# A change to a kernel

A Trainium2 kernel in Tile for eight cores. Each change is traced through the code before it is run; then its result is given, and at the end why.

## The inputs

From the reference program:

~~~python
D_MODEL = 2048
BATCH = 1
SEQ = 256
DEPTH = 1
DEC_BATCH = 1
DEC_SEQ = 256
PAST_LEN = 128
HEAD_DIM = 128
NA_HEADS = 8
GQA_Q_HEADS = 8
GQA_KV_HEADS = 2
GRID_W = 64
NA_ROWS_MAX = 8
NA_COLS = 16
NA_QCOL_BLOCK = 16
NA_KCOL_BLOCK = NA_QCOL_BLOCK + NA_COLS
Q_BLOCK = 128
ROPE_THETA = 10000.0
PLE_DIM = 256
D_FF = -(-8 * D_MODEL // (3 * 256)) * 256
RMS_EPS = 1e-6
NEG_INF = -1e30
NA_WIDTH = NA_HEADS * HEAD_DIM
GQA_Q_WIDTH = GQA_Q_HEADS * HEAD_DIM
GQA_KV_WIDTH = GQA_KV_HEADS * HEAD_DIM
IN_COLS = 3 * NA_WIDTH + GQA_Q_WIDTH + 2 * GQA_KV_WIDTH + 2 * D_MODEL
kernel_name = "hybrid_natten_gqa_sandwich_encoder"
_drawn_inputs = setup_float32
def setup_float32(seed: int = 0) -> dict:
    key = jax.random.key(0)
    ks = jax.random.split(key, 24)
    f32 = jnp.float32
    def w(k, shape, fan_in):
        return jax.random.normal(k, shape, f32) * fan_in ** -0.5
    def gain(k, shape):
        return 1.0 + 0.1 * jax.random.normal(k, shape, f32)
    return {
        "x_prompt": jax.random.normal(ks[0], (BATCH, SEQ, D_MODEL), f32),
        "x_sample": jax.random.normal(ks[1], (DEC_BATCH, DEC_SEQ, D_MODEL), f32),
        "p_prompt": jax.random.normal(ks[2], (DEPTH, BATCH, SEQ, PLE_DIM), f32),
        "p_sample": jax.random.normal(ks[3], (DEPTH, DEC_BATCH, DEC_SEQ, PLE_DIM), f32),
        "g_pre_mix": gain(ks[4], (DEPTH, D_MODEL)),
        "w_in": w(ks[5], (DEPTH, D_MODEL, IN_COLS), D_MODEL),
        "rpb": 0.1 * jax.random.normal(ks[6], (DEPTH, NA_HEADS, 2 * NA_ROWS_MAX - 1, 2 * NA_COLS - 1), f32),
        "g_q": gain(ks[7], (DEPTH, HEAD_DIM)),
        "g_k": gain(ks[8], (DEPTH, HEAD_DIM)),
        "w_branch_a": w(ks[9], (DEPTH, NA_WIDTH, D_MODEL), NA_WIDTH),
        "w_branch_b": w(ks[10], (DEPTH, GQA_Q_WIDTH, D_MODEL), GQA_Q_WIDTH),
        "w_out": w(ks[11], (DEPTH, D_MODEL, D_MODEL), D_MODEL),
        "g_post_mix": gain(ks[12], (DEPTH, D_MODEL)),
        "g_pre_ffn": gain(ks[13], (DEPTH, D_MODEL)),
        "w_ffn_in": w(ks[14], (DEPTH, D_MODEL, 2 * D_FF), D_MODEL),
        "w_ffn_out": w(ks[15], (DEPTH, D_FF, D_MODEL), D_FF),
        "g_post_ffn": gain(ks[16], (DEPTH, D_MODEL)),
        "w_ple": w(ks[17], (DEPTH, PLE_DIM, D_MODEL), PLE_DIM),
        "w_ple_gate": w(ks[18], (DEPTH, D_MODEL, D_MODEL), D_MODEL),
        "g_ple": gain(ks[19], (DEPTH, D_MODEL)),
    }
def setup_float32(seed=0):
    import zlib
    import numpy as np
    out = dict(_drawn_inputs(seed))
    spreads = {}
    factors = {}
    for name, (base, spread) in spreads.items():
        noise = np.random.default_rng([zlib.crc32(name.encode()), seed]).standard_normal(out[name].shape)
        drawn = base * np.exp(spread * noise) if base else spread * noise
        out[name] = __import__('jax').numpy.asarray(drawn.astype(out[name].dtype))
    for name, factor in factors.items():
        out[name] = (out[name] * factor).astype(out[name].dtype)
    return out
def setup_inputs():
    return {k: jnp.asarray(v).astype(jnp.bfloat16) for k, v in setup_float32(0).items()}
~~~

## The kernel

This version passes the check below. Parts that the changes do not touch are left out, as marked.

~~~python
import math
from contextlib import ExitStack
import ml_dtypes
import numpy as np
from concourse import mybir
import concourse.bass as bass
A = mybir.AluOpType
F = mybir.ActivationFunctionType
AX = mybir.AxisListType
BF = mybir.dt.bfloat16
F32 = mybir.dt.float32
G = [list(range(8))]
D = 2048
# ... lines 14 to 21 left out
def rope_tables():
# ... lines 23 to 29 left out
    return np.concatenate(cos + sin, axis=1).astype(np.float32)
# ... lines 31 to 35 left out
def kernel(tc, ins, outs):
    nc = tc.nc
    pid = nc.partition_id()
    V, S, P, T = nc.vector, nc.scalar, nc.gpsimd, nc.tensor
# ... lines 40 to 42 left out
    c_big = nc.inline_tensor(np.concatenate([np.eye(128, dtype=np.float32), na_mask(), rt[0:128], rt[128:256]], axis=1),
# ... lines 44 to 46 left out
    with (
        tc.sbuf_pool(name="wp", bufs=1) as wp,
        tc.sbuf_pool(name="cp", bufs=1) as cp,
        tc.tile_pool(name="dr", bufs=1, space=bass.MemoryType.DRAM) as dr,
        tc.psum_pool(name="pmm", bufs=3) as pmm,
        tc.psum_pool(name="patt", bufs=2) as patt,
        tc.psum_pool(name="ptr", bufs=2) as ptr,
        tc.psum_pool(name="pst", bufs=1) as pst,
    ):
        es = ExitStack()
        tp = ep = es.enter_context(tc.sbuf_pool(name="ep", bufs=2))
        def mm():
            return pmm.tile([128, 2, 256], F32, name="mm")
        chain = []
        def wload(out, in_, depth=4, after=None):
            i = nc.sync.dma_start(out=out, in_=in_)
            if len(chain) >= depth:
                tc.add_manual_dep(i.ins, chain[-depth].ins.name, SYNC, reason="throttle")
            if after is not None:
                tc.add_manual_dep(i.ins, after.ins.name, SYNC, reason="throttle")
            chain.append(i)
# ... lines 68 to 70 left out
        S.dma_start(out=grow[0:16, :], in_=ins["g_pre_mix"][0].rearrange("(k p) -> k p", p=128))
        S.dma_start(out=grow[16:32, :], in_=ins["g_pre_ffn"][0].rearrange("(k p) -> k p", p=128))
        idf = cp.tile([128, 128], F32, name="idf")
        P.dma_start(out=idf[:], in_=c_idf[:, :])
        grow2 = cp.tile([4, 128], BF, name="grow2")
        P.dma_start(out=grow2[0:2, :], in_=ins["g_post_mix"][0].rearrange("(k p) -> k p", p=128))
        P.dma_start(out=grow2[2:4, :], in_=ins["g_post_ffn"][0].rearrange("(k p) -> k p", p=128))
        z = ep.tile([7, 128], BF, name="z", bufs=1)
        V.memset(z[:], 0.0)
        def bc_load(name, src, n):
            t = cp.tile([128, n], BF, name=name)
            a = src[0:1, :]
            P.dma_start(out=t[:], in_=bass.AP(a.tensor, a.offset, [[0, 128], [1, n]]))
            return t
        xin = (ins["x_prompt"][0], ins["x_sample"][0])
        xtok = []
        for s in range(2):
            xt_ = wp.tile([128, 2, D], BF, name=f"xtok{s}", tag="ag", bufs=3)
            xtok.append(xt_)
# ... lines 90 to 92 left out
        wi = ins["w_in"][0]
        def wsl(c0, n):
            return wi[:, bass.ds(c0, n)].rearrange("(k p) n -> p k n", p=128)
# ... lines 96 to 99 left out
        kvh = pid // 4
        quart = pid % 4
        xload(0)
        wload(wg[:, 0:8, 0:256], wsl(pid * 256 + 4608, 256)[:, 0:8, :])
        wload(wg[:, 8:16, 0:256], wsl(pid * 256 + 4608, 256)[:, 8:16, :])
# ... lines 105 to 107 left out
        wload(wqkv[:, :, 0:128], wsl(pid * 128, 128))
        wload(wqkv[:, :, 128:256], wsl(pid * 128 + 1024, 128))
        wload(wqkv[:, :, 256:384], wsl(pid * 128 + 2048, 128))
        wload(wqkv[:, :, 384:512], wsl(pid * 128 + 3072, 128))
        for k in range(0, 16, 8):
            wload(wg[:, k:k + 8, 256:512], wsl(pid * 256 + 6656, 256)[:, k:k + 8, :])
        wpl = wp.tile([128, 2, 256], BF, name="wpl")
        wload(wpl[:], ins["w_ple"][0].rearrange("(k p) n -> p k n", p=128))
        r1 = wp.tile([128, 32, 256], BF, name="r1", tag="r1")
        wba, wo = r1[:, 0:16, :], r1[:, 16:32, :]
        wload(wba[:, 0:8, :], ins["w_branch_a"][0].rearrange("(k p) n -> p k n", p=128))
        wload(wba[:, 8:16, :], ins["w_branch_b"][0].rearrange("(k p) n -> p k n", p=128))
        wor = ins["w_out"][0].rearrange("(k p) n -> p k n", p=128)
        for k in range(0, 16, 8):
            wload(wo[:, k:k + 8, :], wor[:, k:k + 8, :])
        wf = wp.tile([128, 16, 1408], BF, name="wf")
        wfi = ins["w_ffn_in"][0]
        wload(wf[:, :, 704:768], wfi[:, bass.ds(pid * 704 + 5632 + 640, 64)].rearrange("(k p) n -> p k n", p=128), 3)
        for k in range(0, 16, 2):
            for dst, c0, n in ((0, 0, 704), (768, 5632, 640)):
                wload(wf[:, k:k + 2, dst:dst + n],
                      wfi[k * 128:(k + 2) * 128, bass.ds(pid * 704 + c0, n)].rearrange("(k p) n -> p k n", p=128), 3)
        c2 = wp.tile([128, 16384], BF, name="c2", tag="c1")
        wpg = c2[:, 11264:15360].rearrange("p (k n) -> p k n", k=16)
        fB = c2[:, 0:11264].rearrange("p (k n) -> p k n", k=44)
        wpgr = ins["w_ple_gate"][0].rearrange("(k p) n -> p k n", p=128)
        for k in range(0, 16, 4):
            wload(wpg[:, k:k + 4, :], wpgr[:, k:k + 4, :], 2)
        wfo = wp.tile([128, 44, 256], BF, name="wfo", tag="r1")
        def wfo_load(after):
            wfov = ins["w_ffn_out"][0].rearrange("(r f) n -> r f n", f=704)
            for j in range(5):
                for h in range(2):
                    wload(wfo[:, j * 8 + 4 * h:j * 8 + 4 * h + 4, :],
                          wfov[4 * h:4 * h + 4, j * 128:(j + 1) * 128, :].rearrange("r p n -> p r n"), 2, after)
            wrest = wfov[:, 640:704, :].rearrange("(m two) p n -> two p m n", two=2)
            for h in range(2):
                wload(wfo[64 * h:64 * h + 64, 40:44, :], wrest[h], 2, after)
        P.dma_start(out=z[:, 48:79], in_=ins["rpb"][0].rearrange("h a b -> (h a) b")[bass.ds(pid * 15 + 4, 7), :])
        ropek = ep.tile([128, 1, 256], F32, name="ropek", bufs=1)
        P.dma_start(out=ropek[:, 0, :], in_=c_rope[bass.ds((pid % 2) * 128, 128), :])
        gk = bc_load("gk", ins["g_k"], 128)
        gq = bc_load("gq", ins["g_q"], 128)
        cb = ep.tile([128, 576], F32, name="cb", bufs=1)
# ... lines 152 to 155 left out
        P.dma_start(out=rep[:], in_=z[:].rearrange("p (o f) -> p o f", o=1).to_broadcast([7, 64, 128]))
        gple = bc_load("gple", ins["g_ple"], 256)
        ones = cp.tile([128, 1], BF, name="ones")
        V.memset(ones[:], 1.0)
        mh = cp.tile([128, 2], F32, name="mh")
        P.memset(mh[:], -0.5)
        gT = cp.tile([128, 36], F32, name="gT")
        gpm = cp.tile([128, 2], F32, name="gpm")
        pg = ptr.tile([128, 1024], BF, name="tr")
        T.transpose(pg[:, 0:32], grow[:], idb[0:32, 0:32])
        V.tensor_copy(gT[:, 0:32], pg[:, 0:32])
        def post_gains():
            pg = ptr.tile([128, 1024], BF, name="tr")
            T.transpose(pg[:, 0:4], grow2[:], idb[0:4, 0:4])
            V.tensor_copy(gT[:, 32:36], pg[:, 0:4])
            V.tensor_scalar(out=gpm[:], in0=gT[:, 32:34], scalar1=0.5, scalar2=None, op0=A.mult)
        def rstd(dst, ss, n, scale):
            m = tp.tile([128, 2], F32, name="rs_m")
            V.tensor_scalar(out=m[:, 0:n], in0=ss, scalar1=scale, scalar2=EPS, op0=A.mult, op1=A.add)
            return P.tensor_tensor(out=dst, in0=m[:, 0:n], in1=mh[:, 0:n], op=A.pow)
        def bcast(r, name, dt=F32):
            ps = pst.tile([128, 256], F32, name="st")
            for t in range(2):
                T.matmul(ps[:, t * 128:(t + 1) * 128], r[:, t:t + 1].to_broadcast([128, 128]), idf[:], start=True, stop=True)
            o = tp.tile([128, 256], dt, name=name)
            V.tensor_copy(o[:], ps[:])
            return o
        es2 = ExitStack()
        es2.enter_context(tc.manual_schedule(engines={mybir.EngineType.PE, mybir.EngineType.DVE, mybir.EngineType.Activation}))
        xT = wp.tile([128, 16, 512], BF, name="xT")
        rs0 = cp.tile([128, 4], F32, name="rs0")
        rb0 = [None, None]
        def x_sq(s):
            ss4 = tp.tile([128, 2, 2], F32, name="ss4")
            for t in range(2):
                for h in range(2):
                    junk = tp.tile([128, D // 2], BF, name="junk", bufs=1)
                    S.activation(out=junk[:], in_=xtok[s][:, t, h * 1024:(h + 1) * 1024], func=F.Square,
                                 accum_out=ss4[:, h, t:t + 1])
            return ss4
        def x_stage(s, ss4):
            for t in range(2):
                for h in range(2):
                    ps = ptr.tile([128, 8, 128], BF, name="tr")
                    for k in range(8):
                        kk = h * 8 + k
                        T.transpose(ps[:, k, :], xtok[s][:, t, kk * 128:(kk + 1) * 128], idb[:])
                    c = slice((2 * s + t) * 128, (2 * s + t + 1) * 128)
                    V.tensor_tensor(out=xgT[:, h * 8:h * 8 + 8, c], in0=ps[:],
                                    in1=gT[:, h * 8:h * 8 + 8].rearrange("p (k o) -> p k o", o=1).to_broadcast([128, 8, 128]),
                                    op=A.mult)
                    S.copy(xT[:, h * 8:h * 8 + 8, c], ps[:])
            ss = tp.tile([128, 2], F32, name="ssx")
            V.tensor_tensor(out=ss[:], in0=ss4[:, 0, :], in1=ss4[:, 1, :], op=A.add)
            return rstd(rs0[:, 2 * s:2 * s + 2], ss[:], 2, 1.0 / D)
        def rbc(s):
            o = ep.tile([128, 256], F32, name=f"rb0_{s}", bufs=1)
            ps = pst.tile([128, 256], F32, name="st")
            for t in range(2):
                T.matmul(ps[:, t * 128:(t + 1) * 128], rs0[:, 2 * s + t:2 * s + t + 1].to_broadcast([128, 128]), idf[:],
# ... lines 216 to 219 left out
        def b2(ap):
            return ap.rearrange("p (o f) -> p o f", o=1).to_broadcast([128, 2, 256])
        def gate_mm(ps, gi, s, c):
            for k in range(16):
                T.matmul(ps[:, c, :], wg[:, k, gi * 256 + c * 128:gi * 256 + (c + 1) * 128],
                         xgT[:, k, s * 256:(s + 1) * 256], start=(k == 0), stop=(k == 15))
        def gate_fin(ps, gi, s):
            t_ = tp.tile([128, 2, 256], BF, name="gtmp")
            V.tensor_tensor(out=t_[:], in0=ps[:], in1=b2(rb0[s][:]), op=A.mult)
            S.activation(out=tg[:, gi, :, s * 256:(s + 1) * 256], in_=t_[:], func=F.Tanh, scale=0.5)
        ss4 = x_sq(0)
        x_stage(0, ss4)
        ga0 = mm()
# ... lines 233 to 238 left out
        ga1 = mm()
# ... lines 240 to 244 left out
        def rope_tab(tab, g, n):
            C, Sn = tab[:, :, 0:128], tab[:, :, 128:256]
            gb = g[:].rearrange("p (o f) -> p o f", o=1).to_broadcast([128, n, 128])
            P.tensor_tensor(out=C, in0=C, in1=gb, op=A.mult)
            for t in range(n):
                sv = Sn[:, t, :].rearrange("p (a b c) -> p a b c", a=2, b=2)
                gv = g[:].rearrange("p (a b c) -> p a b c", a=2, b=2)
                for b in range(2):
                    P.tensor_tensor(out=sv[:, :, b, :], in0=sv[:, :, b, :], in1=gv[:, :, 1 - b, :], op=A.mult)
            return C, Sn
        def norm_rope(src, n, r, C, Sn, out):
            ss = tp.tile([128, 2], F32, name="ssq")
            jk = tp.tile([128, 128], BF, name="jk")
            for t in range(n):
                S.activation(out=jk[:], in_=src[:, t, :], func=F.Square, scale=r[:, t:t + 1], accum_out=ss[:, t:t + 1])
            t1 = tp.tile([128, 2, 128], F32, name="rt1", bufs=1)
            t2 = tp.tile([128, 2, 128], F32, name="rt2", bufs=1)
            V.tensor_tensor(out=t1[:, 0:n], in0=src, in1=C, op=A.mult)
            fac = tp.tile([128, 2], F32, name="fac")
            rstd(fac[:, 0:n], ss[:, 0:n], n, 1.0 / 128)
            for t in range(n):
# ... lines 266 to 268 left out
                for b in range(2):
                    V.tensor_tensor(out=ov[:, :, b, :], in0=iv[:, :, 1 - b, :], in1=sv[:, :, b, :], op=A.mult)
            V.tensor_tensor(out=t1[:, 0:n], in0=t1[:, 0:n], in1=t2[:, 0:n], op=A.add)
            V.tensor_tensor(out=fac[:, 0:n], in0=fac[:, 0:n], in1=r, op=A.mult)
            for t in range(n):
                V.tensor_scalar(out=out[:, t, :], in0=t1[:, t, :], scalar1=fac[:, t:t + 1], scalar2=None, op0=A.mult)
        Ck, Sk = rope_tab(ropek, gk, 1)
        Cq, Sq = rope_tab(rope, gq, 2)
        with tc.issue_after(pow_b.ins):
            bt = ep.tile([128, 2, 256], BF, name="bt", bufs=1)
            for h in range(2):
                for t in range(2):
                    src = bass.AP(rep.tensor, rep[:].offset + (3 - 2 * t - h) * 8192 + 63, [[127, 64], [8192, 4], [1, 64]])
                    P.dma_start(out=bt[64 * h:64 * h + 64, t, :].rearrange("p (a b) -> p a b", a=4), in_=src)
            ptok = ep.tile([128, 4, 256], BF, name="ptok", tag="junk", bufs=1)
            for s, n in enumerate(("p_prompt", "p_sample")):
                P.dma_start(out=ptok[:, 2 * s:2 * s + 2, :], in_=ins[n][0, 0].rearrange("(t p) f -> p t f", p=128))
        xsel = ep.tile([128, 16, 128], BF, name="xsel", tag="x4k", bufs=1)
        V.tensor_copy(xsel[:], xgT[:, :, bass.ds(quart * 128, 128)])
        rsel = ep.tile([128, 1], F32, name="rsel", bufs=1)
        V.tensor_copy(rsel[:], rs0[:, bass.ds(quart, 1)])
        pkv = mm()
        for k in range(16):
            T.matmul(pkv[:, 0, :], xsel[:, k, :], wqkv[:, k, 512:768], start=(k == 0), stop=(k == 15))
        kvp = ep.tile([128, 2, 128], BF, name="kvp", bufs=1)
        kn = ep.tile([128, 1, 128], BF, name="kn", bufs=1)
        S.mul(kvp[:, 1, :], pkv[:, 0, 128:256], rsel[:])
        norm_rope(pkv[:, 0:1, 0:128], 1, rsel[:], Ck, Sk, kn)
        qk = ep.tile([128, 2, 2, 256], BF, name="qk", bufs=1)
        def qk_proj(s):
            ps = mm()
            for i in range(2):
                for k in range(16):
                    T.matmul(ps[:, i, :], wqkv[:, k, i * 128:(i + 1) * 128], xgT[:, k, s * 256:(s + 1) * 256],
                             start=(k == 0), stop=(k == 15))
            V.tensor_tensor(out=qk[:, s, :, :], in0=ps[:], in1=b2(rb0[s][:]), op=A.mult)
        qk_proj(0)
        pk = ptr.tile([128, 1024], BF, name="tr")
        T.transpose(pk[:, 0:128], kn[:, 0, :], idb[:])
        V.tensor_copy(kvp[:, 0, :], pk[:, 0:128])
        kvall = ep.tile([128, 8, 2, 128], BF, name="kvall", tag="x4k", bufs=1)
        with tc.collective(replica_groups=G, shared_outs=[kvall[:]], sems=1, stream="K") as cc:
            inc = cc.remote_dma_broadcast_einops(kvall[:], kvp[:], remote_sem=cc.sems[0], repeat="R p a f -> S p R a f")
            cc.wait_inc(cc.sems[0], inc, acquire=[kvall[:]])
        kvs = ep.tile([128, 4, 2, 128], BF, name="kvs", bufs=1)
        va = ep.tile([128, 4, 128], BF, name="va", bufs=1)
        qn = ep.tile([128, 4, 128], BF, name="qn", bufs=1)
        qbT = ep.tile([128, 2, 256], BF, name="qbT", bufs=1)
        def vq(s):
            ps = mm()
            for t in range(2):
                tt = 2 * s + t
                for k in range(16):
                    T.matmul(ps[:, t, :], xgT[:, k, tt * 128:(tt + 1) * 128], wqkv[:, k, 256:512],
                             start=(k == 0), stop=(k == 15))
            return ps
        def vq_fin(ps, s):
            for t in range(2):
                S.mul(va[:, 2 * s + t, :], ps[:, t, 0:128], rs0[:, 2 * s + t:2 * s + t + 1])
            norm_rope(ps[:, :, 128:256], 2, rs0[:, 2 * s:2 * s + 2], Cq, Sq, qn[:, 2 * s:2 * s + 2, :])
        def qtr(s):
            pq = ptr.tile([128, 1024], BF, name="tr")
            for t in range(2):
                T.transpose(pq[:, t * 128:(t + 1) * 128], qn[:, 2 * s + t, :], idb[:])
            V.tensor_copy(qbT[:, s, :], pq[:, 0:256])
        biasm = ep.tile([128, 2, 256], F32, name="biasm", bufs=1)
        def scores(s, kind):
            ps = patt.tile([128, 2, 256], F32, name="att")
            for t in range(2):
                if kind == 0:
                    lhs, rhs = qk[:, s, 0, t * 128:(t + 1) * 128], qk[:, s, 1, :]
                else:
                    lhs, rhs = qbT[:, s, t * 128:(t + 1) * 128], kvs[:, 2 * s:2 * s + 2, 0, :]
                T.matmul(ps[:, t, :], lhs, rhs, start=True, stop=True)
            mx = tp.tile([128, 2], F32, name="mx")
            nm = tp.tile([128, 2], F32, name="nm")
            if kind == 0:
                sc = tp.tile([128, 2, 256], F32, name="f512")
                V.scalar_tensor_tensor(out=sc[:], in0=ps[:], scalar=SCALE, in1=biasm[:], op0=A.mult, op1=A.add)
# ... lines 348 to 350 left out
            V.reduce_max(mx[:], src[:], axis=AX.X)
            V.tensor_scalar(out=nm[:], in0=mx[:], scalar1=-es_, scalar2=None, op0=A.mult)
            pe = tp.tile([128, 2, 256], BF, name="pe")
            sm = tp.tile([128, 2], F32, name="sm")
            for t in range(2):
                S.activation(out=pe[:, t, :], in_=src[:, t, :], func=F.Exp, bias=nm[:, t:t + 1], scale=es_,
                             accum_out=sm[:, t:t + 1])
            return pe, sm
        def norm_p(st):
            pe, sm = st
            V.reciprocal(sm[:], sm[:])
            for t in range(2):
                V.tensor_scalar(out=pe[:, t, :], in0=pe[:, t, :], scalar1=sm[:, t:t + 1], scalar2=None, op0=A.mult)
        def p_tr(st):
            pe = st[0]
            pt = ptr.tile([128, 1024], BF, name="tr")
            for kt in range(2):
                for t in range(2):
                    T.transpose(pt[:, kt * 256 + t * 128:kt * 256 + (t + 1) * 128], pe[:, t, kt * 128:(kt + 1) * 128], idb[:])
            pT = tp.tile([128, 2, 256], BF, name="pT")
            V.tensor_copy(pT[:].rearrange("p a b -> p (a b)"), pt[:, 0:512])
            return pT
        STR = ("A", "B")
        def agtile(name):
            return wp.tile([128, 8, 2, 256], BF, name=name, tag="ag", bufs=3)
        atall = [agtile("atall0"), agtile("atall1")]
        def pv(s, kind, pT):
            po = patt.tile([128, 2, 256], F32, name="att")
            for kt in range(2):
                v = va[:, 2 * s + kt, :] if kind == 0 else kvs[:, 2 * s + kt, 1, :]
                T.matmul(po[:, 0, :], v, pT[:, kt, :], start=(kt == 0), stop=(kt == 1))
            at = tp.tile([128, 256], BF, name="at")
            S.copy(at[:], po[:, 0, :])
            full = atall[s]
            with tc.collective(replica_groups=G, shared_outs=[full[:, :, kind, :]], sems=1, stream=f"at{s}{kind}") as cc:
                inc = cc.remote_dma_broadcast_einops(full[:, :, kind, :], at[:], remote_sem=cc.sems[0],
                                                     repeat="R p f -> S p R f")
                cc.wait_inc(cc.sems[0], inc, acquire=[full[:, :, kind, :]])
        eT = cp.tile([128, 4, 256], BF, name="eT")
        def e_mm(s):
            pp = ptr.tile([128, 2, 512], BF, name="tr")
            for t in range(2):
                for k in range(2):
                    T.transpose(pp[:, k, t * 128:(t + 1) * 128], ptok[:, 2 * s + t, k * 128:(k + 1) * 128], idb[:])
            pT2 = tp.tile([128, 2, 256], BF, name="pT")
            V.tensor_copy(pT2[:], pp[:, :, 0:256])
            return pT2
        def e_fin(s, pT2):
            ps = mm()
            for t in range(2):
                for k in range(2):
                    T.matmul(ps[:, t, :], pT2[:, k, t * 128:(t + 1) * 128], wpl[:, k, :], start=(k == 0), stop=(k == 1))
            S.copy(eT[:, 2 * s:2 * s + 2, :], ps[:])
        qk_proj(1)
        V.tensor_tensor(out=biasm[:].rearrange("p a (b c) -> p (a b) c", c=64),
                        in0=bt[:].rearrange("p a (b c) -> p (a b) c", c=64),
                        in1=mask.rearrange("p (o c) -> p o c", o=1).to_broadcast([128, 8, 64]), op=A.add)
        na = [scores(0, 0), None]
        vps = vq(0)
        norm_p(na[0])
        na[1] = scores(1, 0)
        vq_fin(vps, 0)
        vps = vq(1)
        norm_p(na[1])
        pT = p_tr(na[0])
        vq_fin(vps, 1)
        gb = mm()
        gate_mm(gb, 1, 0, 0)
        pv(0, 0, pT)
        qtr(0)
        pT = p_tr(na[1])
        V.tensor_copy(kvs[:], kvall[:, bass.ds(kvh * 4, 4), :, :])
        gate_mm(gb, 1, 0, 1)
        pv(1, 0, pT)
        qtr(1)
        gq0 = scores(0, 1)
        norm_p(gq0)
        gate_fin(gb, 1, 0)
        gb = mm()
        gate_mm(gb, 1, 1, 0)
        gq1 = scores(1, 1)
        pT = p_tr(gq0)
        norm_p(gq1)
        pe0 = e_mm(0)
        pv(0, 1, pT)
        gate_mm(gb, 1, 1, 1)
        pT = p_tr(gq1)
        e_fin(0, pe0)
        pv(1, 1, pT)
        gate_fin(gb, 1, 1)
        pe1 = e_mm(1)
        e_fin(1, pe1)
        es2.close()
        def allgather(dst, src, s):
            with tc.collective(replica_groups=G, shared_outs=[dst[:]], sems=1, stream=STR[s]) as cc:
                inc = cc.remote_dma_broadcast_einops(dst[:], src[:], remote_sem=cc.sems[0], repeat="R p a f -> S p R a f")
                cc.wait_inc(cc.sems[0], inc, acquire=[dst[:]])
# ... lines 448 to 460 stand in the diff
                                 start=(r == 0), stop=(r == 7))
                u = tp.tile([128, 2, 256], F32, name="f512")
# ... lines 463 to 534 stand in the diff
            fall.append(fa)
            fl = tp.tile([128, 5, 256], BF, name="fl", bufs=1)
# ... lines 537 to 623 stand in the diff
~~~

## The check

Each version is built for the chip and then run in the instruction-level simulator with its race detector on. The run must end, and the outputs must be finite and agree with the reference within bounds. A version can fail by a data race, a semaphore race, a deadlock, NaN or inf, wrong values, a read of memory that it has not written, or a refusal by the build. The simulator fills memory that was never written with NaN and refuses most reads of bytes that still belong to an earlier tile. Tile gives a tile its slot at its first write; tiles of one tag take their slots in the order in which the code first writes them, while other ready work may be reordered; a deadlock over slots is found when the kernel is built.

## Change 1, to the kernel above

~~~diff
--- before.py
+++ after.py
@@ -448,13 +448,30 @@
         es.close()
         tp = lp = es.enter_context(tc.sbuf_pool(name="lp", bufs=2, reuse_waits="tile"))
         hloc = lp.tile([128, 2, 512], F32, name="hloc", bufs=1)
-        V.tensor_copy(hloc[:], xT[:, bass.ds(pid * 2, 2), :])
+        es3 = ExitStack()
+        es3.enter_context(tc.manual_schedule(engines={mybir.EngineType.PE, mybir.EngineType.DVE, mybir.EngineType.Activation}))
+        mmc = [0]
+        def mm5():
+            mmc[0] += 1
+            if mmc[0] % 5 in (2, 4):
+                return patt.tile([128, 2, 256], F32, name="att")
+            return mm()
+        def hook(hooks, key):
+            if key in hooks:
+                hooks[key]()
+        def scale_wf(eng, k):
+            if eng is S:
+                S.mul(wf[:, k, :], wf[:, k, :], gT[:, 16 + k:17 + k])
+            else:
+                V.tensor_scalar(out=wf[:, k, :], in0=wf[:, k, :], scalar1=gT[:, 16 + k:17 + k], scalar2=None, op0=A.mult)
         mall = []
+        for k in range(6, 16):
+            scale_wf(S, k)
         for s in range(2):
             ts = slice(s * 256, (s + 1) * 256)
             ps2 = []
             for br in range(2):
-                ps = mm()
+                ps = mm5()
                 for c in range(2):
                     for r in range(8):
                         T.matmul(ps[:, c, :], wba[:, br * 8 + r, c * 128:(c + 1) * 128], atall[s][:, r, br, :],
@@ -463,72 +480,105 @@
                 V.scalar_tensor_tensor(out=u[:], in0=tg[:, br, :, ts], scalar=1.0, in1=ps[:], op0=A.add, op1=A.mult)
                 ps2.append(u)
             m2 = tp.tile([128, 2, 256], BF, name="m2")
-            last_m2 = V.tensor_tensor(out=m2[:], in0=ps2[0][:], in1=ps2[1][:], op=A.add)
+            V.tensor_tensor(out=m2[:], in0=ps2[0][:], in1=ps2[1][:], op=A.add)
             full = agtile(f"mall{s}")
             mall.append(full)
             allgather(full, m2, s)
-        def stat(sq, s, name):
-            ps = pst.tile([128, 256], F32, name="st")
-            for t in range(2):
-                for c in range(2):
-                    T.matmul(ps[:, t:t + 1], sq[:, c, t * 128:(t + 1) * 128], ones[:], start=(c == 0), stop=(c == 1))
-            o = tp.tile([128, 2], F32, name="stl")
-            V.tensor_copy(o[:], ps[:, 0:2])
-            return stat_x(o, s, 1.0 / D)
-        def stat_x(o, s, scale):
-            rec = tp.tile([128, 8, 2], F32, name="strec", bufs=3)
-            with tc.collective(replica_groups=G, shared_outs=[rec[:]], sems=1, stream="s" + STR[s]) as cc:
-                inc = cc.remote_dma_broadcast_einops(rec[:], o[:], remote_sem=cc.sems[0], repeat="R p f -> S p R f")
-                cc.wait_inc(cc.sems[0], inc, acquire=[rec[:]])
-            sm = tp.tile([128, 2], F32, name="stsum")
-            V.reduce_sum(sm[:], rec[:].rearrange("p r t -> p t r"), axis=AX.X)
-            r = tp.tile([128, 2], F32, name="str")
-            rstd(r[:], sm[:], 2, scale)
-            return r
+            for k in ((0, 1, 2, 3), (4, 5))[s]:
+                scale_wf(V, k)
+        V.tensor_copy(hloc[:], xT[:, bass.ds(pid * 2, 2), :])
         def bk(ap, n):
             return ap.rearrange("p (o f) -> p o f", o=1).to_broadcast([128, n, 256])
-        def sandwich(ps, s, gcol, sqs, first):
-            ts = slice(s * 256, (s + 1) * 256)
-            yg = tp.tile([128, 2, 256], F32, name="yg")
-            pay = tp.tile([128, 2, 256], BF, name="pay")
+        class Stat:
+            def __init__(self, s, name, scale=1.0 / D):
+                self.s, self.name, self.scale = s, name, scale
+            def mm(self, sq):
+                ps = pst.tile([128, 256], F32, name="st")
+                for t in range(2):
+                    for c in range(2):
+                        T.matmul(ps[:, t:t + 1], sq[:, c, t * 128:(t + 1) * 128], ones[:], start=(c == 0), stop=(c == 1))
+                o = tp.tile([128, 2], F32, name="stl")
+                V.tensor_copy(o[:], ps[:, 0:2])
+                self.send(o)
+            def send(self, o):
+                self.rec = tp.tile([128, 8, 2], F32, name="strec", bufs=4)
+                with tc.collective(replica_groups=G, shared_outs=[self.rec[:]], sems=1, stream="s" + STR[self.s]) as cc:
+                    inc = cc.remote_dma_broadcast_einops(self.rec[:], o[:], remote_sem=cc.sems[0], repeat="R p f -> S p R f")
+                    cc.wait_inc(cc.sems[0], inc, acquire=[self.rec[:]])
+            def red(self):
+                sm = tp.tile([128, 2], F32, name="stsum")
+                V.reduce_sum(sm[:], self.rec[:].rearrange("p r t -> p t r"), axis=AX.X)
+                self.r = tp.tile([128, 2], F32, name="str")
+                rstd(self.r[:], sm[:], 2, self.scale)
+            def bc(self):
+                ps = ptr.tile([128, 512], F32, name="tr")[:, 0:256]
+                for t in range(2):
+                    T.matmul(ps[:, t * 128:(t + 1) * 128], self.r[:, t:t + 1].to_broadcast([128, 128]), idf[:],
+                             start=True, stop=True)
+                return ps
+        class Sandwich:
+            def __init__(self, ps, s, gcol, sqs, name):
+                self.s = s
+                self.yg = tp.tile([128, 2, 256], F32, name="yg")
+                pay = tp.tile([128, 2, 256], BF, name="pay")
+                self.sq = tp.tile([128, 2, 256], BF, name="sq")
+                S.activation(out=self.sq[:], in_=ps[:], func=F.Square, scale=sqs)
+                for c in range(2):
+                    V.tensor_scalar(out=pay[:, c, :], in0=ps[:, c, :], scalar1=gcol[:, c:c + 1], scalar2=None, op0=A.mult)
+                for c in range(2):
+                    S.mul(self.yg[:, c, :], ps[:, c, :], gcol[:, c:c + 1])
+                self.pay, self.name = pay, name
+                self.st = Stat(s, name)
+            def stat_mm(self):
+                self.st.mm(self.sq)
+                self.full = agtile(f"{self.name}all{self.s}")
+                allgather(self.full, self.pay, self.s)
+            def red(self):
+                self.st.red()
+            def bc(self):
+                self.ps = self.st.bc()
+                self.rbb = tp.tile([128, 256], BF, name="rbb")
+                V.tensor_copy(self.rbb[:], self.ps)
+            def chunk(self, k0, n):
+                ts = slice(self.s * 256, (self.s + 1) * 256)
+                fv = self.full[:].rearrange("p r c f -> p (r c) f")[:, k0:k0 + n, :]
+                V.tensor_tensor(out=fv, in0=fv, in1=bk(self.rbb[:], n), op=A.mult)
+                V.tensor_tensor(out=xT[:, k0:k0 + n, ts], in0=xT[:, k0:k0 + n, ts], in1=fv, op=A.add)
+            def local(self):
+                ts = slice(self.s * 256, (self.s + 1) * 256)
+                V.tensor_tensor(out=self.yg[:], in0=self.yg[:], in1=bk(self.ps, 2), op=A.mult)
+                self.last = V.tensor_tensor(out=hloc[:, :, ts], in0=hloc[:, :, ts], in1=self.yg[:], op=A.add)
+        def sq_h(s):
             sq = tp.tile([128, 2, 256], BF, name="sq")
-            for c in range(2):
-                V.tensor_scalar(out=pay[:, c, :], in0=ps[:, c, :], scalar1=gcol[:, c:c + 1], scalar2=None, op0=A.mult)
-            S.activation(out=sq[:], in_=ps[:], func=F.Square, scale=sqs)
-            for c in range(2):
-                S.mul(yg[:, c, :], ps[:, c, :], gcol[:, c:c + 1])
-            full = agtile(f"{'mix' if first else 'y'}all{s}")
-            allgather(full, pay, s)
-            r = stat(sq, s, "r")
-            rb = bcast(r, "rbf")
-            rbb = tp.tile([128, 256], BF, name="rbb")
-            V.tensor_copy(rbb[:], rb[:])
-            fv = full[:].rearrange("p r c f -> p (r c) f")
-            for q in range(4):
-                V.tensor_tensor(out=fv[:, 4 * q:4 * q + 4, :], in0=fv[:, 4 * q:4 * q + 4, :], in1=bk(rbb[:], 4), op=A.mult)
-                V.tensor_tensor(out=xT[:, 4 * q:4 * q + 4, ts], in0=xT[:, 4 * q:4 * q + 4, ts], in1=fv[:, 4 * q:4 * q + 4, :],
-                                op=A.add)
-            V.tensor_tensor(out=yg[:], in0=yg[:], in1=bk(rb[:], 2), op=A.mult)
-            return V.tensor_tensor(out=hloc[:, :, ts], in0=hloc[:, :, ts], in1=yg[:], op=A.add)
-        with tc.issue_after(last_m2.ins):
-            for k in range(16):
-                V.tensor_scalar(out=wf[:, k, :], in0=wf[:, k, :], scalar1=gT[:, 16 + k:17 + k], scalar2=None, op0=A.mult)
-        r2b = []
-        for s in range(2):
-            ts = slice(s * 256, (s + 1) * 256)
-            ps = mm()
+            S.activation(out=sq[:], in_=hloc[:, :, s * 256:(s + 1) * 256], func=F.Square)
+            return sq
+        def wout(s, hooks):
+            ps = mm5()
             for c in range(2):
                 for k in range(16):
+                    hook(hooks, (c, k))
                     T.matmul(ps[:, c, :], wo[:, k, c * 128:(c + 1) * 128], mall[s][:, k // 2, k % 2, :],
                              start=(k == 0), stop=(k == 15))
-            last_h = sandwich(ps, s, gpm, 0.5, True)
-            sq = tp.tile([128, 2, 256], BF, name="sq")
-            S.activation(out=sq[:], in_=hloc[:, :, ts], func=F.Square)
-            r = stat(sq, s, "r2")
-            r2b.append(bcast(r, "r2b"))
-        wfo_load(last_h)
-        fall, frest = [], []
-        for s in range(2):
+            return ps
+        sa = Sandwich(wout(0, {}), 0, gpm, 0.5, "mix")
+        sb = Sandwich(wout(1, {(0, 8): sa.stat_mm}), 1, gpm, 0.5, "mix")
+        sb.stat_mm()
+        sa.red()
+        sa.bc()
+        sa.chunk(0, 2)
+        sa.chunk(2, 2)
+        sa.local()
+        wfo_load(sa.last)
+        sqa = sq_h(0)
+        sa.chunk(4, 4)
+        r2 = [Stat(0, "r2"), Stat(1, "r2")]
+        r2b = [None, None]
+        def r2_bc(s):
+            ps = r2[s].bc()
+            r2b[s] = tp.tile([128, 256], F32, name="r2b")
+            V.tensor_copy(r2b[s][:], ps)
+        fall = []
+        def ffn_in(s, hooks):
             ts = slice(s * 256, (s + 1) * 256)
             fa = fB if s else wp.tile([128, 44, 256], BF, name="fall0", tag="wq_fa")[:]
             fr = tp.tile([64, 8, 256], BF, name="fr", bufs=1)
@@ -537,87 +587,149 @@
             fs = tp.tile([64, 256], BF, name="fs", bufs=1)
             def lhs(gu, j, k):
                 return wf[:, k, gu * 768 + j * 128:gu * 768 + (j + 1) * 128]
-            def evac(psg, psu, dst, n):
+            def evac(j, psg, psu, dst, n):
                 gs = tp.tile([128, 256], BF, name="gs")
                 V.tensor_tensor(out=gs[0:n], in0=psg, in1=r2b[s][0:n], op=A.mult)
                 sl = tp.tile([128, 256], BF, name="sl")
                 S.activation(out=sl[0:n], in_=gs[0:n], func=F.Silu)
-                V.tensor_tensor(out=gs[0:n], in0=sl[0:n], in1=r2b[s][0:n], op=A.mult)
-                V.tensor_tensor(out=dst, in0=psu, in1=gs[0:n], op=A.mult)
-            with tc.collective(replica_groups=G, shared_outs=[fa, fr[:]], sems=6, stream=STR[s]) as cc:
-                def send(j):
-                    if j < 5:
-                        d, sr = fa[:, j * 8:(j + 1) * 8, :], fl[:, j, :]
-                    else:
-                        d, sr = fr[:], fs[:]
-                    inc = cc.remote_dma_broadcast_einops(d, sr, remote_sem=cc.sems[j], repeat="R p f -> S p R f")
-                    cc.wait_inc(cc.sems[j], inc, acquire=[d])
-                pss = [mm(), mm()]
-                for k in range(16):
-                    for j in range(2):
-                        for gu in range(2):
-                            T.matmul(pss[j][:, gu, :], lhs(gu, j, k), xT[:, k, ts], start=(k == 0 and gu == 0), stop=(k == 15),
-                                     skip_group_check=True)
+                V.tensor_tensor(out=gs[0:n], in0=psu, in1=r2b[s][0:n], op=A.mult)
+                V.tensor_tensor(out=dst, in0=sl[0:n], in1=gs[0:n], op=A.mult)
+                if j < 5:
+                    d, sr = fa[:, j * 8:(j + 1) * 8, :], fl[:, j, :]
+                else:
+                    d, sr = fr[:], fs[:]
+                with tc.collective(replica_groups=G, shared_outs=[d], sems=1, stream=f"f{s}{j % 2}") as cc:
+                    inc = cc.remote_dma_broadcast_einops(d, sr, remote_sem=cc.sems[0], repeat="R p f -> S p R f")
+                    cc.wait_inc(cc.sems[0], inc, acquire=[d])
+            pss = [mm5(), mm5()]
+            for k in range(16):
+                hook(hooks, ("k", k))
                 for j in range(2):
-                    evac(pss[j][:, 0, :], pss[j][:, 1, :], fl[:, j, :], 128)
-                    send(j)
-                for j in range(2, 5):
-                    ps = mm()
                     for gu in range(2):
-                        for k in range(16):
-                            T.matmul(ps[:, gu, :], lhs(gu, j, k), xT[:, k, ts], start=(k == 0), stop=(k == 15))
-                    evac(ps[:, 0, :], ps[:, 1, :], fl[:, j, :], 128)
-                    send(j)
-                ps = mm()
-                for k in range(16):
-                    T.matmul(ps[:, 0, :], wf[:, k, 640:768], xT[:, k, ts],
-                             start=(k == 0), stop=(k == 15))
-                evac(ps[0:64, 0, :], ps[64:128, 0, :], fs[:], 64)
-                send(5)
+                        T.matmul(pss[j][:, gu, :], lhs(gu, j, k), xT[:, k, ts], start=(k == 0 and gu == 0), stop=(k == 15),
+                                 skip_group_check=True)
+            hook(hooks, "pair")
+            for j in range(2, 5):
+                ps = mm5()
+                pss.append(ps)
+                for gu in range(2):
+                    for k in range(16):
+                        T.matmul(ps[:, gu, :], lhs(gu, j, k), xT[:, k, ts], start=(k == 0), stop=(k == 15))
+                    hook(hooks, (j, gu))
+                if j == 2:
+                    for jj in range(2):
+                        evac(jj, pss[jj][:, 0, :], pss[jj][:, 1, :], fl[:, jj, :], 128)
+                        hook(hooks, ("e", jj))
+                evac(j, ps[:, 0, :], ps[:, 1, :], fl[:, j, :], 128)
+                hook(hooks, ("e", j))
+            ps = mm5()
+            for k in range(16):
+                T.matmul(ps[:, 0, :], wf[:, k, 640:768], xT[:, k, ts], start=(k == 0), stop=(k == 15))
+            evac(5, ps[0:64, 0, :], ps[64:128, 0, :], fs[:], 64)
+            hook(hooks, "end")
             frv = fr[:].rearrange("p (m two) f -> p two m f", two=2)
-            for h in range(2):
-                V.tensor_copy(fa[64 * h:64 * h + 64, 40:44, :], frv[:, h, :, :])
-        h2t = []
-        for s in range(2):
-            ps = mm()
+            def rest():
+                for h in range(2):
+                    V.tensor_copy(fa[64 * h:64 * h + 64, 40:44, :], frv[:, h, :, :])
+            return rest
+        def h_k8():
+            sa.chunk(8, 4)
+            r2[0].mm(sqa)
+            sa.chunk(12, 4)
+            sb.red()
+        def h_pair():
+            sb.bc()
+            r2[0].red()
+        def h_j3():
+            r2[1].mm(sq_h(1))
+        hooks = {("k", 8): h_k8, "pair": h_pair, (2, 0): lambda: r2_bc(0),
+                 ("e", 0): lambda: sb.local(), ("e", 1): lambda: (sb.chunk(0, 4), sb.chunk(4, 4)),
+                 (3, 0): h_j3, ("e", 2): lambda: (sb.chunk(8, 4), sb.chunk(12, 4)),
+                 ("e", 3): lambda: r2[1].red(), "end": lambda: r2_bc(1)}
+        rest0 = ffn_in(0, hooks)
+        rest1 = ffn_in(1, {("e", 1): rest0})
+        def ffn_out(s, hooks):
+            ps = mm5()
             for kt in range(44):
+                hook(hooks, kt)
                 for c in range(2):
                     T.matmul(ps[:, c, :], wfo[:, kt, c * 128:(c + 1) * 128], fall[s][:, kt, :],
                              start=(kt == 0 and c == 0), stop=(kt == 43), skip_group_check=True)
-            sandwich(ps, s, gT[:, 34:36], 1.0, False)
-        for s in range(2):
-            ts = slice(s * 256, (s + 1) * 256)
-            ps = mm()
-            for k in range(16):
-                for t in range(2):
-                    T.matmul(ps[:, t, :], xT[:, k, s * 256 + t * 128:s * 256 + (t + 1) * 128], wpg[:, k, :],
-                             start=(k == 0 and t == 0), stop=(k == 15), skip_group_check=True)
-            ph = patt.tile([128, 2, 256], F32, name="att")
-            for t in range(2):
-                for c in range(2):
-                    T.transpose(ph[:, t, c * 128:(c + 1) * 128], hloc[:, c, s * 256 + t * 128:s * 256 + (t + 1) * 128], idf[:])
-            ht = tp.tile([128, 2, 256], F32, name="f512")
-            S.copy(ht[:], ph[:])
-            th = tp.tile([128, 2, 256], BF, name="th", tag="pay")
-            S.activation(out=th[:], in_=ps[:], func=F.Tanh, scale=0.5)
-            z2 = tp.tile([128, 2, 256], F32, name="yg")
-            V.scalar_tensor_tensor(out=z2[:], in0=th[:], scalar=1.0, in1=eT[:, 2 * s:2 * s + 2, :], op0=A.add, op1=A.mult)
-            o = tp.tile([128, 2], F32, name="stl")
-            for t in range(2):
-                jk = tp.tile([128, 256], BF, name="jk2", tag="sl")
-                S.activation(out=jk[:], in_=z2[:, t, :], func=F.Square, scale=0.5, accum_out=o[:, t:t + 1])
-            V.scalar_tensor_tensor(out=z2[:], in0=z2[:], scalar=0.5, in1=bk(gple[:], 2), op0=A.mult, op1=A.mult)
-            r = stat_x(o, s, 1.0 / D)
-            of = tp.tile([128, 2, 256], BF, name="of", tag="m2")
-            for t in range(2):
-                V.scalar_tensor_tensor(out=of[:, t, :], in0=z2[:, t, :], scalar=r[:, t:t + 1], in1=ht[:, t, :],
-                                       op0=A.mult, op1=A.add)
-            full = agtile(f"oall{s}")
-            fo = full[:].rearrange("p r c f -> p (r c f)").rearrange("p (t r f) -> p t r f", t=2, r=8)
-            with tc.collective(replica_groups=G, shared_outs=[full[:]], sems=2, stream=STR[s]) as cc:
-                for t in range(2):
-                    inc = cc.remote_dma_broadcast_einops(fo[:, t], of[:, t, :], remote_sem=cc.sems[t], repeat="R p f -> S p R f")
-                    cc.wait_inc(cc.sems[t], inc, acquire=[fo[:, t]])
-            for t in range(2):
-                nc.sync.dma_start(out=outs[s][0, t * 128:(t + 1) * 128, :].rearrange("p (r f) -> p r f", r=8), in_=fo[:, t])
+            return ps
+        ya = Sandwich(ffn_out(0, {40: rest1}), 0, gT[:, 34:36], 1.0, "y")
+        def h_y():
+            ya.bc()
+            for k in range(0, 16, 4):
+                ya.chunk(k, 4)
+            ya.local()
+        yb = Sandwich(ffn_out(1, {6: ya.stat_mm, 24: ya.red, 36: h_y}), 1, gT[:, 34:36], 1.0, "y")
+        yb.stat_mm()
+        class Ple:
+            def __init__(self, s):
+                self.s = s
+                self.ps = mm()
+            def mm(self, k0, n):
+                s = self.s
+                for k in range(k0, k0 + n):
+                    for t in range(2):
+                        T.matmul(self.ps[:, t, :], xT[:, k, s * 256 + t * 128:s * 256 + (t + 1) * 128], wpg[:, k, :],
+                                 start=(k == 0 and t == 0), stop=(k == 15), skip_group_check=True)
+            def z(self):
+                s = self.s
+                th = tp.tile([128, 2, 256], BF, name="th", tag="pay")
+                z2 = tp.tile([128, 2, 256], F32, name="z2", tag="yg")
+                o = tp.tile([128, 2], F32, name="stl")
+                for t in range(2):
+                    S.activation(out=th[:, t, :], in_=self.ps[:, t, :], func=F.Tanh, scale=0.5)
+                for t in range(2):
+                    V.scalar_tensor_tensor(out=z2[:, t, :], in0=th[:, t, :], scalar=1.0, in1=eT[:, 2 * s + t, :],
+                                           op0=A.add, op1=A.mult)
+                for t in range(2):
+                    jk = tp.tile([128, 256], BF, name="jk2", tag="sl")
+                    S.activation(out=jk[:], in_=z2[:, t, :], func=F.Square, scale=0.5, accum_out=o[:, t:t + 1])
+                self.st = Stat(s, "ple")
+                self.st.send(o)
+                V.scalar_tensor_tensor(out=z2[:], in0=z2[:], scalar=0.5, in1=bk(gple[:], 2), op0=A.mult, op1=A.mult)
+                self.z2 = z2
+            def h(self):
+                s = self.s
+                ph = patt.tile([128, 2, 256], F32, name="att")
+                for t in range(2):
+                    for c in range(2):
+                        T.transpose(ph[:, t, c * 128:(c + 1) * 128], hloc[:, c, s * 256 + t * 128:s * 256 + (t + 1) * 128], idf[:])
+                self.ht = tp.tile([128, 2, 256], F32, name="f512")
+                S.copy(self.ht[:], ph[:])
+            def out(self):
+                s = self.s
+                r = self.st.r
+                of = tp.tile([128, 2, 256], BF, name="of", tag="m2")
+                full = agtile(f"oall{s}")
+                fo = full[:].rearrange("p r c f -> p (r c f)").rearrange("p (t r f) -> p t r f", t=2, r=8)
+                for t in range(2):
+                    V.scalar_tensor_tensor(out=of[:, t, :], in0=self.z2[:, t, :], scalar=r[:, t:t + 1], in1=self.ht[:, t, :],
+                                           op0=A.mult, op1=A.add)
+                with tc.collective(replica_groups=G, shared_outs=[full[:]], sems=2, stream=STR[s]) as cc:
+                    for t in range(2):
+                        inc = cc.remote_dma_broadcast_einops(fo[:, t], of[:, t, :], remote_sem=cc.sems[t], repeat="R p f -> S p R f")
+                        cc.wait_inc(cc.sems[t], inc, acquire=[fo[:, t]])
+                for t in range(2):
+                    nc.sync.dma_start(out=outs[s][0, t * 128:(t + 1) * 128, :].rearrange("p (r f) -> p r f", r=8), in_=fo[:, t])
+        pa = Ple(0)
+        pa.mm(0, 16)
+        pa.h()
+        pa.z()
+        yb.red()
+        yb.bc()
+        pb = Ple(1)
+        for k0, n in ((0, 2), (2, 2), (4, 4), (8, 4), (12, 4)):
+            yb.chunk(k0, n)
+            pb.mm(k0, n)
+        yb.local()
+        pb.h()
+        pa.st.red()
+        pa.out()
+        pb.z()
+        pb.st.red()
+        pb.out()
+        es3.close()
         es.close()
~~~

### Trace

1. Hunks in order.
 - hloc copy moved below the mix loop. `es3` opens a manual schedule for PE, DVE and Activation. `mm5` splits PSUM tiles between `pmm` (3) and `patt` (2). `scale_wf` runs on S for k 6 to 15 and on V for k 0 to 5.
 - `stat`/`sandwich` become classes `Stat` and `Sandwich`. `strec` goes from bufs 3 to 4. The broadcast uses a `tr` bank instead of `st`.
 - `wout`, `r2_bc`, and the order of chunks change. `wfo_load` now follows `sa.last`.
 - `ffn_in` gets hooks, reordered evacuation, and one collective per j on streams `f{s}{j % 2}`. `rest` is deferred.
 - `ffn_out` gets hooks. `Ple` splits the tail, with tags `pay`, `yg`, `sl`, `m2`.

2. Moved hloc copy. `V.tensor_copy(hloc[:], xT[:, bass.ds(pid * 2, 2), :])` must see xT before any residual add. The first writer of xT after it is `sa.chunk(0, 2)`, which comes later in the code. The first reader of hloc is `sa.local()`. The copy still precedes both.

3. wf scaling. Every k is scaled exactly once: S takes 6..15, V takes (0,1,2,3) at s=0 and (4,5) at s=1, both in the mix loop. The first matmul on wf is in `ffn_in(0)`. Does S block a cycle? It waits for the wf loads, which wait only on the earlier throttle chain and not on the new S work. Operands are bf16 SBUF in and out with a `[128,1]` F32 scale, legal on ACT.

4. In-order engines make PSUM slots the main deadlock risk. `mmc % 5 in (2, 4)` picks patt. Numbering the calls: mix #1–#4, wout #5, #6, ffn_in(0) #7–#12, ffn_in(1) #13–#18, ffn_out #19, #20.
 - pmm order: #1, #3, #5, #6, #8, #10, #11, #13, #15, #16, #18, #20, pa, pb. With three slots #6 needs #1's readers, #10 needs #5's, #11 needs #6's, #13 needs #8's (evac 1 of s=0), #15 needs #10's (evac 3), #18 needs #13's (evac 0 of s=1), #20 needs #15's, pa needs #16's, pb needs #18's.
 - patt order: #2, #4, #7, #9, #12, #14, #17, #19, pa.h, pb.h. #12 needs #7's evac 0, emitted during j=2. #14 needs #9's evac 2. #19 needs #14's.
 Each reader is written before the matmul needing its slot. The delayed evacuation of pair 0/1 until after the j=2 matmuls holds #7, #8, #9 together; #9 uses the patt slot of #4, long drained. No cycle here.

5. `tr` tiles, two slots, 512 fp32 = 2048 bytes, one bank each. Order: sa, sb, r2[0], r2[1], ya, yb. sa.ps lives until `sa.local()`, before `ffn_in(0)`. sb.ps is opened at "pair" and read by `sb.local` at ("e",0). Between them r2_bc(0) at (2,0) takes sa's freed slot. r2_bc(1) at "end" takes r2[0]'s slot, freed by its copy at (2,0). `yb.bc` waits r2[1]'s copy. Two live at most, so the count suffices. Total banks stay 3+2+2+1 = 8.

6. Hook order against data.
 - `ffn_in(0)` k=0..7 reads xT chunks 0–7, updated by `sa.chunk(0,2)`, `(2,2)`, `(4,4)` beforehand. At k=8 the hook emits `(8,4)` and `(12,4)` before the k=8 matmul. k=15 is covered.
 - r2b[0]: r2[0].mm at k=8, red at "pair", bc at (2,0), first use in evac 0 after both j=2 halves. It exists by then.
 - `h_j3` squares `hloc[:, :, 256:512]`; `sb.local` ran at ("e",0) inside j=2, earlier than (3,0).
 - xT for s=1: chunks at e0..e2, the last being `sb.chunk(12, 4)` at ("e",2), before `ffn_in(1)`. r2b[1]: red at ("e",3), bc at "end".
 All values are the updated ones, not stale.

7. Single-buffer tiles `fr`, `fl`, `fs`. Does `ffn_in(1)` block on `fr`? Its second fr is written by the j=5 collective; rest0, the reader of the first, is emitted at ("e",1), earlier. Second `fl` write (evac 0, s=1) waits for the s=0 sends, all issued before and none depending on s=1 work. `rest1` at kt=40 of `ffn_out(0)` precedes `ffn_out(1)`, whose kt=40 reads those blocks; rest0 precedes `ffn_out(0)`. The `fr` question is closed by `ffn_in(1, {("e", 1): rest0})`.

8. Rotating SBUF tags.
 - `ag` (3): mix0 needs atall1's readers (mix loop), mix1 needs mall0's (`wout(0)`), y0 needs mall1's (`wout(1)`), y1 needs all sa chunks, oall0 the sb chunks, oall1 the ya chunks. All earlier.
 - `yg` (2): sa, sb, ya, yb, pa.z2, pb.z2. ya needs sa.local; yb needs sb.local; pa.z2 needs ya.local in `h_y`; pb.z2 needs `yb.local()`, called before `pb.z()`.
 - `sq` (2): sqa needs sa.sq's matmuls, inside `wout(1)`; sq_h(1) needs `sb.stat_mm()`.
 - `str` (2): r2[0].red needs sa.bc; r2[1].red needs sb.bc at "pair"; pa.red needs ya.bc; pb.red needs yb.bc.
 - `strec` (4): y0 reuses mix0, reduced by `sa.red()`.
 None waits on something later in the same queue.

9. Does wfo, sharing `r1` with wba and wo, overwrite wo too early? `wfo_load(sa.last)` is written after both wouts, and the slot is released only after every accessor of r1, so the earlier trigger (s=0 instead of s=1) opens no race.

10. Arithmetic and operands. evac: silu(g·r)·(u·r) is the same product as before, regrouped. gs is rewritten after Silu reads it, an ACT-to-DVE hazard that Tile tracks. For j=5 `psu` starts at PSUM partition 64 with `r2b[s][0:64]` at SBUF 0. The Trainium skill's vector page restricts two SBUF inputs from different quadrants; here only one is in SBUF. `local` multiplies SBUF yg by PSUM `self.ps`, a single PSUM tensor input, which that skill's PSUM page allows.

11. Accumulation groups. The Trainium skill's PSUM page says a `first_mm` clears its whole bank on the written quadrants. Hooks put foreign matmuls between accumulating ones: `sa.stat_mm` at (0,8) writes `st`, `h_k8` writes `st`, `ya.stat_mm` at kt=6 writes `st`, `ya.bc` writes `tr`. Those are other banks than the open group. The pair keeps `start=(k == 0 and gu == 0)`, clearing once per bank.

12. Collectives. Each j now has its own block with one semaphore; j=0,2,4 share stream f{s}0 and j=1,3,5 f{s}1, each with its own `d` and wait. This is serial reuse of a stream, the form `sA` has in mix, r2, y, ple. Stream accounting inside the builder is not printed; no printed line shows two waits mixed. Space: `strec` grows by one 64-byte tile before padding, while the `rbf` fp32 pair is gone.

13. Names. `mm()` inside `Ple.__init__` resolves to the enclosing function, not to the method, because class scope is not searched. `tp` is already lp. `last_m2` and `bcast` have no remaining users here.

14. Weighing: no fault is met. The riskiest new dependency is the strict order with single-buffer `fr` and delayed pair evacuation, closed by `{("e", 1): rest0}` and by patt supplying #9. The remaining doubt is the builder's handling of the added streams. A pass is expected.

Verdict before the run: it passes the check (chance of passing: 77 in 100).

### Result

The version passed the check.

## Why change 1 passed

A near version deadlocked:

~~~text
concourse.bass_interp.DeadlockException: Deadlock detected!
Tile st_1287 (needed by I-1288, InstMatmult from kernel.py::516) is waiting for a slot of tag 'st' (without tag= or offset=, a tile's tag is its name) of pool 'pst' (bufs=1); all of that tag's slots are held by st_1259.
If the tiles on a line above must be live at the same time, raise bufs= for their tag or give some of them another tag.
Core 0, ins I-1289, InstMatmult from kernel.py::516 deadlocked waiting for instruction I-1288, InstMatmult from kernel.py::516 to start in instruction I-1289
[cut]
~~~

From that version to this one:

~~~diff
--- before.py
+++ after.py
@@ -512,5 +512,5 @@
                 rstd(self.r[:], sm[:], 2, self.scale)
             def bc(self):
-                ps = pst.tile([128, 256], F32, name="st")
+                ps = ptr.tile([128, 512], F32, name="tr")[:, 0:256]
                 for t in range(2):
                     T.matmul(ps[:, t * 128:(t + 1) * 128], self.r[:, t:t + 1].to_broadcast([128, 128]), idf[:],
@@ -539,5 +539,5 @@
                 self.ps = self.st.bc()
                 self.rbb = tp.tile([128, 256], BF, name="rbb")
-                V.tensor_copy(self.rbb[:], self.ps[:])
+                V.tensor_copy(self.rbb[:], self.ps)
             def chunk(self, k0, n):
                 ts = slice(self.s * 256, (self.s + 1) * 256)
@@ -547,5 +547,5 @@
             def local(self):
                 ts = slice(self.s * 256, (self.s + 1) * 256)
-                V.tensor_tensor(out=self.yg[:], in0=self.yg[:], in1=bk(self.ps[:], 2), op=A.mult)
+                V.tensor_tensor(out=self.yg[:], in0=self.yg[:], in1=bk(self.ps, 2), op=A.mult)
                 self.last = V.tensor_tensor(out=hloc[:, :, ts], in0=hloc[:, :, ts], in1=self.yg[:], op=A.add)
         def sq_h(s):
@@ -577,5 +577,5 @@
             ps = r2[s].bc()
             r2b[s] = tp.tile([128, 256], F32, name="r2b")
-            V.tensor_copy(r2b[s][:], ps[:])
+            V.tensor_copy(r2b[s][:], ps)
         fall = []
         def ffn_in(s, hooks):
~~~

The place most likely to break is the scale tile made by `bc`. `sb.bc()` at `"pair"` opens it, and its last reader is `sb.local()` at `("e", 0)`. Between them, at `(2, 0)`, `r2_bc(0)` opens another.

PE and DVE are in the manual schedule, so DVE runs the copy into `r2b[0]`, then evac 0, then `sb.local()`. That copy needs the matmul of `r2_bc(0)`, which needs a free slot. With one slot, the slot is freed only by `sb.local()`, behind the copy: a cycle.

The near version had `ps = pst.tile([128, 256], F32, name="st")`, and `pst` has `bufs=1`. Its message agrees: the matmul in `bc` needs `st_1287`, and `st_1259` holds every `st` slot. By the code, the pair is r2[0] waiting on sb, since no other `bc` opens a tile while an earlier one still has a reader queued behind it.

The line `ps = ptr.tile([128, 512], F32, name="tr")[:, 0:256]` removes the cycle: tag `tr` has two slots. sa is done at `sa.local()`, so sb takes one slot and `r2_bc(0)` the other. In the part that the change adds, `st` then serves only `Stat.mm`, whose tile one copy drains. The rule comes from the code's order and the message: in a queue under a manual schedule, a tile's last reader must not stand behind an instruction that needs its slot, or behind one that waits for such an instruction.

The trace in hindsight. The forecast was right. Step 5 decided it: it listed the `tr` tiles in order, saw that `r2_bc(0)` opens between `sb.bc` and `sb.local`, and counted two live tiles for two slots. Step 14 named other dependencies as the riskiest.

Step 6 is false where it says "chunks at e0..e2": `("e", 0)` runs only `sb.local()`; the four sb chunks run at `("e", 1)` and `("e", 2)`. Its conclusion stands, since `sb.chunk(12, 4)` still precedes `ffn_in(1)`.

The slot orders of steps 4 and 8 recount correctly. The pass settles step 12's doubt over the added streams for this checker; a chip run is not run.

To carry over. When hooks interleave work under a manual schedule, count for each PSUM tag the tiles live between opening and last reader, and check that no queue puts that reader behind an instruction needing the same slot.
